# A change to a kernel

A Trainium2 kernel in raw Bass. Each change is traced through the code before it is run; then its result is given, and at the end why.

## The inputs

From the reference program:

~~~python
D_MODEL = 1024
BATCH = 1
SEQ = 256
DEPTH = 2
GRID_W = 64
CTX_LEN = 256
HEAD_DIM = 64
ROPE_BASE = 10000.0
NORM_EPS = 1e-6
GN_EPS = 1e-5
NEG_INF = -1e30
NA_HEADS = D_MODEL // HEAD_DIM // 2
NA_ROWS = 8
NA_COLS = 16
RET_HEADS = D_MODEL // HEAD_DIM // 2
RET_CHUNK = 128
W_A = NA_HEADS * HEAD_DIM
W_B = RET_HEADS * HEAD_DIM
AB_SPLITS = (W_A, 2 * W_A, 3 * W_A, 3 * W_A + W_B, 3 * W_A + 2 * W_B, 3 * W_A + 3 * W_B)
AB_IN = 3 * W_A + 4 * W_B
AB_OUT = W_A + W_B
SWA_Q_HEADS = D_MODEL // HEAD_DIM
SWA_KV_HEADS = 4
SWA_WINDOW = 128
SWA_Q_W = SWA_Q_HEADS * HEAD_DIM
SWA_KV_W = SWA_KV_HEADS * HEAD_DIM
SWA_IN = SWA_Q_W + 2 * SWA_KV_W
SWA_OUT = SWA_Q_W
PEER_HEADS = 8
PEER_KEYS = 128
PEER_EXPERTS = PEER_KEYS * PEER_KEYS
PEER_TOPK = 16
PEER_QDIM = 256
PEER_BLOCK = 128
kernel_name = 'hybrid_na_retention_swa_peer'
_drawn_inputs = setup_inputs
def setup_inputs(seed: int = 0) -> dict:
    key = jax.random.key(seed)
    ks = jax.random.split(key, 24)
    f32 = jnp.float32
    n_even = (DEPTH + 1) // 2
    n_odd = DEPTH // 2
    nrm = lambda k, shape, s: jax.random.normal(k, shape, f32) * s
    base_decay = jnp.log(-jnp.log1p(-jnp.power(2.0, -5.0 - jnp.arange(RET_HEADS, dtype=f32))))
    return {
        'x': nrm(ks[0], (BATCH, SEQ, D_MODEL), 1.0),
        'c': nrm(ks[1], (BATCH, D_MODEL), 1.0),
        'ctx': nrm(ks[2], (BATCH, CTX_LEN, D_MODEL), 1.0),
        'c_ctx': nrm(ks[3], (D_MODEL,), 1.0),
        'mod_w': nrm(ks[4], (DEPTH, D_MODEL, 6 * D_MODEL), D_MODEL ** -0.5),
        'mod_b': nrm(ks[5], (DEPTH, 6 * D_MODEL), 0.02),
        'norm1_g': 1.0 + nrm(ks[6], (DEPTH, D_MODEL), 0.02),
        'norm2_g': 1.0 + nrm(ks[7], (DEPTH, D_MODEL), 0.02),
        'ab_w_in': nrm(ks[8], (n_even, D_MODEL, AB_IN), D_MODEL ** -0.5),
        'ab_w_out': nrm(ks[9], (n_even, AB_OUT, D_MODEL), AB_OUT ** -0.5),
        'na_q_norm': 1.0 + nrm(ks[10], (n_even, HEAD_DIM), 0.02),
        'na_k_norm': 1.0 + nrm(ks[11], (n_even, HEAD_DIM), 0.02),
        'na_rpb': nrm(ks[12], (n_even, NA_HEADS, 2 * NA_ROWS - 1, 2 * NA_COLS - 1), 0.1),
        'ret_log_decay': base_decay[None, None, :] + nrm(ks[13], (n_even, 2, RET_HEADS), 0.05),
        'swa_w_in': nrm(ks[14], (n_odd, D_MODEL, SWA_IN), D_MODEL ** -0.5),
        'swa_w_out': nrm(ks[15], (n_odd, SWA_OUT, D_MODEL), SWA_OUT ** -0.5),
        'swa_q_norm': 1.0 + nrm(ks[16], (n_odd, HEAD_DIM), 0.02),
        'swa_k_norm': 1.0 + nrm(ks[17], (n_odd, HEAD_DIM), 0.02),
        'swa_sink': nrm(ks[18], (n_odd, SWA_Q_HEADS), 0.5),
        'peer_w_q': nrm(ks[19], (DEPTH, D_MODEL, PEER_HEADS * PEER_QDIM), D_MODEL ** -0.5),
        'peer_sub_keys': nrm(ks[20], (DEPTH, PEER_HEADS, 2, PEER_KEYS, PEER_QDIM // 2), (PEER_QDIM // 2) ** -0.5),
        'peer_u': nrm(ks[21], (DEPTH, PEER_EXPERTS, D_MODEL), D_MODEL ** -0.5),
        'peer_v': nrm(ks[22], (DEPTH, PEER_EXPERTS, D_MODEL), 0.5),
    }
def setup_inputs(seed=0):
    import zlib
    import numpy as np
    out = dict(_drawn_inputs(seed))
    spreads = {}
    factors = {'na_q_norm': 5.492,
     'na_k_norm': 4.765,
     'na_rpb': 3.386,
     'swa_q_norm': 8.0,
     'swa_k_norm': 8.0,
     'swa_sink': 8.0}
    for name, (base, spread) in spreads.items():
        noise = np.random.default_rng([zlib.crc32(name.encode()), seed]).standard_normal(out[name].shape)
        drawn = base * np.exp(spread * noise) if base else spread * noise
        out[name] = __import__('jax').numpy.asarray(drawn.astype(out[name].dtype))
    for name, factor in factors.items():
        out[name] = (out[name] * factor).astype(out[name].dtype)
    return out
~~~

## The kernel

This version passes the check below. Parts that the changes do not touch are left out, as marked.

~~~python
from contextlib import ExitStack
import numpy as np
import concourse.bass as bass
from concourse import mybir
ALU = mybir.AluOpType
ACT = mybir.ActivationFunctionType
AX = mybir.AxisListType.X
F32 = mybir.dt.float32
U32 = mybir.dt.uint32
P = 128
D = 1024
KC = D // P
TOK = 256
NT = 2 * TOK // P
HD = 64
# ... lines 16 to 18 left out
NEG = -1e30
LOWEST = -3.4e38
HEADS0 = 8
HEADS1, KV1 = 16, 4
BLK = 512
NW = 3
PH = 8
TOPK = 16
NU = 6
NV = 6
# ... lines 29 to 34 stand in the diff
T_IOTA = T_DIST + 2 * TOK
T_PERM = T_IOTA + TOPK
T_SUM4 = T_PERM + P
T_MASK = T_SUM4 + 2
T_END = T_MASK + 7 * P
def constant_table():
# ... lines 41 to 46 left out
    rope = np.concatenate([np.cos(ang), -np.sin(ang), np.sin(ang)], axis=1)
    t[:, T_ROPE:T_DIST] = rope.reshape(2, P, 96).transpose(1, 0, 2).reshape(P, 192)
# ... lines 49 to 56 stand in the diff
    t[8 * (n // 32) + 32 * (n // 8 % 4) + n % 8, T_PERM + n] = 1.0
    return t
# ... lines 59 to 71 left out
    total, at, out = sum(costs), 0.0, []
# ... lines 73 to 76 left out
def backbone(nc, a, out):
    with ExitStack() as ctx:
        def sb(name, shape, dt=F32):
            return ctx.enter_context(nc.sbuf_tensor(name, shape, dt))
        def sem(name):
            return ctx.enter_context(nc.semaphore(name))
        PASS = [(0, [2, 3]), (0, [0, 1]), (1, [0]), (1, [1])]
        NORM = [(0, [2, 3]), (0, [0, 1]), (1, [2, 3]), (1, [0]), (1, [1])]
        KIND0 = ["q", "k", "v", "rq", "rk", "rv", "gate"]
        UNITS, U_OF = [], []
        for l, tl in NORM:
            a0 = len(UNITS)
            if l == 0:
# ... lines 90 to 106 stand in the diff
        RET = [0, HEADS0, 3 * HEADS0]
        RMS = {k: n for n, k in enumerate([("n1", 0), ("n2", 0), ("n1", 1), ("n2", 1), ("n1", 2), ("n1", 3),
                                           ("n1", 4), ("n2", 2), ("n2", 3)])}
        ROW = {k: n for n, k in enumerate([(p, w) for p in range(4) for w in ("g1", "g2", "A2", "sh2")
                                           if (p, w) != (3, "g2")])}
        VEC = {"g1": 2, "sh2": 3, "A2": 4, "g2": 5}
        X = sb("resid", [P, NT, D])
        W = sb("wring", [P, NW, 2048])
        G2 = sb("g2_rows", [P, 2, D])
        TB = sb("table", [P, T_MASK])
        VC = sb("vec_cols", [P, P])
        MC = [sb(f"mod_cols{l}", [P, 48, 2]) for l in range(2)]
        SC = sb("silu_c", [P, KC, 32])
        gains = sb("gains", [P, 4, HD])
        LG = sb("log_gamma", [P, 4, 16])
# ... lines 122 to 127 stand in the diff
        TOPI = sb("top_idx", [P, 3, 16, TOPK], U32)
        IDX = sb("idx", [P, NR, TOPK], U32)
        BEST = sb("best", [P, NR, TOPK])
        EXPS = sb("exps", [P, NR, TOPK])
        EZ = sb("exp_sum", [P, 3, NR])
# ... lines 133 to 141 left out
        H2 = sb("h2", [P, 3, D])
        AR = sb("arena", [P, 18432])
        PS = ctx.enter_context(nc.psum_tensor("ps", [P, 8, 512], F32))
        ident = TB[:, T_ID:T_ID + P]
        perm = TB[:, T_PERM:T_SUM4]
        def view(a0, n, pattern, **k):
            return AR[:, a0:a0 + n].rearrange(pattern, **k)
        QA = view(0, 2048, "p (w c n) -> p w c n", w=2, c=4)
        KA = view(2048, 4096, "p (w c n) -> p w c n", w=2, c=4)
        VA = view(6144, 4096, "p (w t n) -> p w t n", w=2, t=NT)
        SK = view(0, 2048, "p (h n) -> p h n", h=16)
        K1T = view(2048, 2048, "p (c n) -> p c n", c=4)
        V1 = view(4096, 1024, "p (t n) -> p t n", t=NT)
        MASK = AR[:, 5120:5120 + 7 * P]
        Q1T = view(6144, 2048, "p (t c n) -> p t c n", t=2, c=8)
        O = view(10240, 2048, "p (t n) -> p t n", t=2)
        XN = O
        HT = view(12288, 2048, "p (k n) -> p k n", k=KC)
        M0 = 14336
# ... lines 161 to 163 left out
        PB = view(M0, 1024, "p (b n) -> p b n", b=2)
        PT = view(M0 + 1024, 1024, "p (b k n) -> p b k n", b=2, k=4)
        NB = view(M0 + 2048, 2048, "p (b t n) -> p b t n", b=2, t=2)
        ST = view(M0, 2048, "p (b w n) -> p b w n", b=2, w=2)
# ... lines 168 to 176 stand in the diff
            return PS[:, 6 if l == 0 and b >= 4 else b % 2, :]
        def MT(l):
            return PS[:, 7 if l == 0 else 5, :]
        QTB = view(M0, 512, "p (b n) -> p b n", b=2)
        ld_tab, ld_x, ld_row, ld_g = sem("ld_tab"), sem("ld_x"), sem("ld_row"), sem("ld_g")
        setup_t, setup_sc, sc_zero, dv = sem("setup_t"), sem("setup_sc"), sem("sc_zero"), sem("dve_chain")
        ld_mask = sem("ld_mask")
# ... lines 184 to 186 left out
        row_mm, row_ev = sem("row_mm"), sem("row_ev")
        n_ms, n_rt, n_rs = sem("n_ms"), sem("n_rt"), sem("n_rs")
        n1_xn, n1_tr, n1_ev = sem("n1_xn"), sem("n1_tr"), sem("n1_ev")
        pr_half, pr_mm, pr_free, pr_sq, pr_ms = sem("pr_half"), sem("pr_mm"), sem("pr_free"), sem("pr_sq"), sem("pr_ms")
# ... lines 191 to 196 stand in the diff
        op_tr, op_ev, op_half, op_mm, op_x = sem("op_tr"), sem("op_ev"), sem("op_half"), sem("op_mm"), sem("op_x")
        sk_in, n2_h, n2_tr, n2_ev = sem("sk_in"), sem("n2_h"), sem("n2_tr"), sem("n2_ev")
        pq_mm, pq_ev, ps_mm, tp_done = sem("pq_mm"), sem("pq_ev"), sem("ps_mm"), sem("tp_done")
# ... lines 200 to 204 left out
        v_used, tile_added, st_out = sem("v_used"), sem("tile_added"), sem("st_out")
        blocks = []
        def group(kind, l, n, b, split, freed):
            for half in range(2):
                blocks.append(((kind, n, b, half), kind, l, b, split, half, freed[half]))
        for n in range(4):
            group("mod", 0, 0, n, "K", [(mod_mm, 2 * n + 1), (mod_mm, 2 * n + 2)])
        def in_groups(j):
# ... lines 213 to 219 stand in the diff
                group("out", PASS[p][0], p, b, "K", [(op_half, o0 + nt * (b + 1)), (op_mm, o0 + nt * (b + 1))])
# ... lines 221 to 228 left out
        for n in range(12):
            group("mod", 1, 1, n, "K", [(mod_mm, 24 + 2 * n + 1), (mod_mm, 24 + 2 * n + 2)])
# ... lines 231 to 236 stand in the diff
            n = place[key]
            eng.wait_ge(w_in[n % NW], 16 * (n // NW + 1))
            return W[:, n % NW, :]
        def c_norm(j):
            return [2.0] + [0.5 * len(NORM[j][1])] * 4
# ... lines 242 to 249 stand in the diff
        def c_out(p):
            nt = len(PASS[p][1])
            return [1.8] + [0.5] * (2 * nt) + [6.8] * (2 * nt)
        def c_prep(p):
            nt = len(PASS[p][1])
            return [1.8] * 3 + [2.5] + [0.5] * (4 * nt) + [1.95 * nt] * 16 + [0.5]
        def table_of(*parts):
            out = {}
            for costs, first, last in parts:
                for s in spread(costs, first, last):
                    out[s] = out.get(s, 0) + 1
# ... lines 261 to 272 stand in the diff
                yield from s
# ... lines 274 to 283 left out
        def steps_at(T0, slot, steps):
            for _ in range(BESIDE[T0].get(slot, 0)):
                next(steps)
# ... lines 287 to 344 left out
        def _(pe):
            def turn(dst, src, n=P):
                return nc.tensor.transpose(dst, src, ident[0:n, 0:n])
            def ada(l, blocks_of_ada):
                for b in blocks_of_ada:
                    if l == 0 and b >= 5:
                        pe.wait_ge(mod_row, b)
                    for half in range(2):
                        w = w_wait(pe, ("mod", l, b, half)).rearrange("p (k n) -> p k n", n=512)
                        for q in range(4):
                            mm = nc.tensor.matmul(MP(l, b)[32 * q:32 * q + 32, :], SC[:, 4 * half + q, :], w[:, q, :],
                                                  start=half == 0, stop=half == 1, skip_group_check=True)
                        mm.then_inc(mod_mm, 1)
                        if half == 0 and b > blocks_of_ada[0]:
                            mod_turn(l, b - 1)
                        yield
                mod_turn(l, blocks_of_ada[-1])
                yield
# ... lines 363 to 371 left out
            def row(p, which):
                l, tl = PASS[p]
                c, v, n = tl[0] // 2, VEC[which], ROW[p, which]
                pe.wait_ge(mc_done, l + 2)
                if n:
                    pe.wait_ge(row_ev, n)
                for k in range(KC):
                    mm = nc.tensor.matmul(PS[:, 4 + k // 4, (k % 4) * P:(k % 4 + 1) * P],
                                          MC[l][:, v * KC + k, c:c + 1].broadcast_to([P, P]), ident, start=True, stop=True)
                mm.then_inc(row_mm, 1)
            def norm1(j):
                yield
                tl = NORM[j][1]
                nt = len(tl)
# ... lines 386 to 391 stand in the diff
                        pe.wait_ge(n1_ev, u - 1)
                    for kk in range(2):
                        for e in range(nt):
                            mm = turn(PS[:, 2 + m % 2, (kk * nt + e) * P:(kk * nt + e + 1) * P],
                                      XN[:, tl[e] % 2, (2 * m + kk) * P:(2 * m + kk + 1) * P])
                    mm.then_inc(n1_tr, 1)
# ... lines 398 to 407 stand in the diff
                        if u >= 3:
                            pe.wait_ge(pr_free, u - 2)
# ... lines 410 to 416 left out
                    if m >= u0 and UNITS[m][3] in TURNED:
                        n = turned[m]
                        pe.wait_ge(pr_qn, n + 1)
                        if n >= 2:
                            pe.wait_ge(pr_ev, n - 1)
                        for c in range(4):
# ... lines 423 to 471 stand in the diff
                        for c, kt in enumerate(kts):
                            val = VA[:, 0, kt, h * HD:(h + 1) * HD] if l == 0 else V1[:, kt, (h // 4) * HD:(h // 4 + 1) * HD]
# ... lines 474 to 479 stand in the diff
                pe.wait_ge(at_o, I_OF[p][1])
                pe.wait_ge(at_exp, I_OF[p][1])
# ... lines 482 to 506 left out
            def outp(p):
                l, tl = PASS[p]
# ... lines 509 to 516 stand in the diff
                    if n >= 2:
# ... lines 518 to 523 left out
                for u in range(2 * nt):
# ... lines 525 to 527 left out
                    for half in range(2):
# ... lines 529 to 532 left out
                        mm.then_inc((op_half, op_mm)[half], 1)
                    yield
            def prep(p):
# ... lines 536 to 542 stand in the diff
                pe.wait_ge(op_x, 2 * (t0 + nt))
# ... lines 544 to 603 left out
            turn(PS[:, 7, 0:16], W[0:16, 2, P:2 * P], 16).then_inc(setup_t, 1)
            pe.wait_ge(setup_sc, 1)
            for _ in chain(ada(0, range(4)), norm1(0), proj(0), beside(chain(attn(0), ret(0)), ada(0, range(4, 12))), outp(0)):
# ... lines 607 to 617 stand in the diff
                act.dma_start(NB[:, h % 2, :, 0:TOK], a["nab"][h].rearrange("(t p) n -> p t n", p=P)).then_inc(nb_in[h % 2], 16)
            def root(which, n, tl):
                act.wait_ge(n_ms, RMS[which, n] + 1)
                lo, hi = tl[0], tl[-1] + 1
                nc.scalar.activation(st[:, 2, lo:hi], st[:, 1, lo:hi], ACT.Sqrt).then_inc(n_rt, 1)
            def ada(l, bs):
                for b in bs:
                    yield
                    act.wait_ge(mod_mm, 24 * l + 2 * b + 2)
                    if b >= 2:
                        act.wait_ge(mod_tr, 12 * l + b - 1)
                    nc.scalar.activation(MR(l, b), MP(l, b), ACT.Copy).then_inc(mod_row, 1)
                    yield
                yield
            def norm1(j):
                l, tl = NORM[j]
                root("n1", j, tl)
                act.wait_ge(n_rs, RMS["n1", j] + 1)
                for t in tl:
                    nc.scalar.activation(XN[:, t % 2, :], X[:, t, :], ACT.Copy, scale=st[:, 3, t:t + 1]).then_inc(n1_xn, 1)
                yield
                for m in range(4):
# ... lines 640 to 645 stand in the diff
                        wd = 256 if UNITS[u][3] == "kv" else 512
                        act.wait_ge(pr_mm, u + 1)
# ... lines 648 to 658 left out
                    if m >= u0 and UNITS[m][3] in TURNED:
# ... lines 660 to 663 left out
                        if l == 0:
# ... lines 665 to 700 stand in the diff
                act.wait_ge(lg_done, 1)
# ... lines 702 to 722 left out
            def outp(p):
                l, tl = PASS[p]
                nt, t0 = len(tl), T_OF[p]
                yield
                for n in range(2 * nt):
                    t, q = tl[n // 2], n % 2
                    act.wait_ge(op_tr, 2 * t0 + n + 1)
                    if n == 0 and p < 3:
                        act.dma_start(SK, a["subk"][l]).then_inc(sk_in, 16)
                    nc.scalar.activation(HT[:, 4 * q:4 * q + 4, (t % 2) * P:(t % 2 + 1) * P],
                                         PS[:, 2 + n % 2, :].rearrange("p (c n) -> p c n", c=4), ACT.Copy).then_inc(op_ev, 1)
                    yield
                for u in range(2 * nt):
                    yield
# ... lines 737 to 777 left out
            def gathers(T0, T1_, steps):
                exps(8 * T0)
                exps(8 * T0 + 1)
                for slot in range(S1 * T0, S1 * T1_ + LAG):
                    if slot % TOPK == 0 and S1 * T0 < slot <= S1 * T1_:
# ... lines 783 to 789 stand in the diff
                    if slot % TOPK == 4 and 8 * T0 + 2 <= g < 8 * T1_:
                        exps(g)
                assert next(steps, "end") == "end"
# ... lines 793 to 802 left out
            nc.scalar.activation(LG[:, 0, :], LG[:, 3, :], ACT.Exp).then_inc(lg_e, 1)
            act.wait_ge(ld_x, 32)
            for _ in chain(ada(0, range(4)), norm1(0), proj(0), beside(chain(attn(0), ret(0)), ada(0, range(4, 12))), outp(0)):
# ... lines 806 to 816 stand in the diff
            def link(ins):
                count[0] += 1
                ins.then_inc(dv, 1)
                v.wait_ge(dv, count[0])
# ... lines 821 to 830 left out
            def row(dst, p, which):
                n = ROW[p, which]
                v.wait_ge(row_mm, n + 1)
                nc.vector.tensor_copy(dst, PS[:, 4:6, :].rearrange("p b n -> p (b n)")).then_inc(row_ev, 1)
# ... lines 835 to 846 left out
            def ada(l, bs):
                for _ in range(2 * len(bs)):
                    yield
                mod_cols(l, bs[0], bs[-1] + 1)
                yield
# ... lines 852 to 881 left out
            def heads(x):
                return x.rearrange("p (h d) -> p h d", d=HD)
# ... lines 884 to 894 left out
            def part_b(u):
# ... lines 896 to 941 left out
                for e in range(2):
                    if t < 2:
                        ins = nc.vector.tensor_tensor(q4[:, :, e, :], heads(T1[:, 0:256]), heads(T2[:, 0:256]), ALU.add)
                    else:
                        ins = nc.vector.tensor_copy(q4[:, :, e, :], heads(base))
# ... lines 947 to 967 stand in the diff
                            ins = nc.vector.tensor_reduce(neg_max, PS[:, i % 2, 0:nk], AX, ALU.max, negate=True)
                        else:
                            if i - 2 >= i0:
                                v.wait_ge(at_tr, i - 1)
                            if l == 0:
# ... lines 973 to 985 stand in the diff
                        nc.vector.tensor_copy(PT[:, m % 2, 0:nk // P, :], PS[:, 2 + m % 2, 0:nk].rearrange("p (k n) -> p k n", n=P))\
                          .then_inc(at_pT, 1)
                    if i - 2 >= i0:
# ... lines 989 to 1000 stand in the diff
                if n >= 1:
# ... lines 1002 to 1005 left out
            def ret(p):
# ... lines 1007 to 1039 left out
                for t in range(2):
                    oc = heads(OC[:, t, :])
                    link(nc.vector.tensor_tensor(oc, oc, gst[:, 3, t, :].unsqueeze(2).broadcast_to([P, 8, HD]), ALU.mult))
                    nc.vector.tensor_tensor(O[:, t, 512:1024], OC[:, t, :], O[:, t, 512:1024], ALU.mult).then_inc(rt_o, 1)
                v.wait_ge(rt_o, 2 * p + 2)
                yield
# ... lines 1046 to 1053 stand in the diff
                v.wait_ge(row_ev, ROW[p, "g1"] + 1)
                for u in range(2 * nt):
# ... lines 1056 to 1076 stand in the diff
                    v.wait_ge(u_dot, S1 * (t0 + nt - 3))
                rms("n2", p, tl, lambda t: H2[:, (t0 + tl.index(t)) % 3, :])
# ... lines 1079 to 1086 stand in the diff
                    yield
                for hp in range(17):
# ... lines 1089 to 1161 left out
            def add_tile(T):
# ... lines 1163 to 1170 left out
                ins.then_inc(tile_added, 1)
                v.wait_ge(tile_added, T + 1)
            def gathers(T0, T1_, steps):
# ... lines 1174 to 1180 stand in the diff
                        add_tile(slot // S1 - 1)
                    if slot >= S1 * T1_:
# ... lines 1183 to 1207 left out
            mod_cols(0, 0, 4)
            for _ in chain(n0, proj(0), beside(chain(attn(0), ret(0)), ada(0, range(4, 12))), outp(0)):
# ... lines 1210 to 1220 stand in the diff
def kernel(**inputs):
# ... lines 1222 to 1244 left out
~~~

## The check

Each version is built for the chip and then run in the instruction-level simulator with its race detector on. The run must end, and the outputs must be finite and agree with the reference within bounds. A version can fail by a data race, a semaphore race, a deadlock, NaN or inf, wrong values, a read of memory that it has not written, or a refusal by the build. The simulator fills memory that was never written with NaN and refuses most reads of bytes that still belong to an earlier tile. The race detector takes semaphore waits and drains, with what follows from them, as order. Queue order serves between TensorE's matmuls and transposes, except in the row-tile case below; on another engine it does not order a compute instruction's write after an earlier compute instruction's read, whatever the distance. It also counts as data races, when nothing orders them, two engines on one PSUM bank and 32-partition quadrant, reads included; two matmuls from different row tiles of one tiling mode into one bank and quadrant; and two Pool instructions in which different Q7 cores both read or both write the same 16 partitions, the cores being counted from each operand's start partition. A wait on an engine's compute instruction covers its earlier compute instructions. Most reads of SBUF or PSUM bytes last written under another tensor's name are refused, padding included.

## Change 1, to the kernel above

~~~diff
--- before.py
+++ after.py
@@ -29,6 +29,7 @@
 NR = 4
 PAIR = 2 * TOPK
 LAG = PAIR + 4
+ACT_AFTER, DVE_AFTER = 1, 2
 T_ID = 0
 T_ROPE = T_ID + P
 T_DIST = T_ROPE + 2 * 96
@@ -49,8 +50,8 @@
     i, j = np.arange(TOK)[None, :], np.arange(TOK)[:, None]
     t[:, T_DIST:T_DIST + 2 * TOK] = (i - j).reshape(2, P, TOK).transpose(1, 0, 2).reshape(P, 2 * TOK)
     out = np.abs(i - j) > WINDOW
-    t[:, T_MASK:T_MASK + P] = np.where(out, NEG, 0.0)[P:, :P]
-    t[:, T_MASK + 4 * P:T_MASK + 5 * P] = np.where(out, NEG, 0.0)[:P, P:]
+    t[:, T_MASK + 2 * P:T_MASK + 3 * P] = np.where(out, NEG, 0.0)[P:, :P]
+    t[:, T_MASK + 6 * P:T_END] = np.where(out, NEG, 0.0)[:P, P:]
     t[:, T_IOTA:T_PERM] = np.arange(TOPK)
     t[:, T_SUM4:T_MASK] = np.arange(P)[:, None] % 32 == np.arange(2)
     n = np.arange(P)
@@ -90,17 +91,24 @@
                 UNITS += [(0, g, t, k) for g, k in enumerate(KIND0) for t in tl]
             else:
                 UNITS += [(1, 2, t, "kv") for t in tl]
-                if tl[0] < 2:
-                    UNITS += [(1, g, t, "q") for g in range(2) for t in tl]
+                if tl[0] == 0:
+                    UNITS += [(1, g, 0, "q") for g in range(2)]
             U_OF.append((a0, len(UNITS)))
+        UNITS += [(1, g, 1, "q") for g in range(2)]
+        U_OF.append((U_OF[-1][1], len(UNITS)))
         NORMED, TURNED = ("q", "k", "kv"), ("q", "k", "kv", "rq", "rk")
         normed = [sum(u[3] in NORMED for u in UNITS[:n]) for n in range(len(UNITS) + 1)]
         turned = [sum(u[3] in TURNED for u in UNITS[:n]) for n in range(len(UNITS) + 1)]
         ITEMS, I_OF = [], []
-        for l, tl in PASS:
+        for l, heads_of, tl in ((0, HEADS0, [2, 3]), (0, HEADS0, [0, 1]), (1, HEADS1, [0]), (1, KV1, [0]), (1, HEADS1, [1])):
             a0 = len(ITEMS)
-            ITEMS += [(l, h, t) for h in range((HEADS0, HEADS1)[l]) for t in tl]
+            ITEMS += [(l, h, t) for h in range(heads_of) for t in tl]
             I_OF.append((a0, len(ITEMS)))
+        EARLY, LATE = 2, 3
+        LAST_I = [I_OF[n][1] for n in (0, 1, LATE, 4)]
+        J_OF = [0, 1, 3, 4, 5]
+        KEYS1 = [2, 3, 0, 1]
+        LATE_S = [(0, 1), (6, 7)]
         XN_OF = np.cumsum([0] + [len(tl) for _, tl in NORM]).tolist()
         T_OF = np.cumsum([0] + [len(tl) for _, tl in PASS]).tolist()
         TILE = [(l, t) for l, tl in PASS for t in tl]
@@ -122,6 +130,7 @@
         sink = sb("sink", [P, 2, HEADS1])
         st = sb("stats", [P, 4, NT])
         sums = sb("sums", [P, 3, 16])
+        late = sb("late_sums", [P, 4, 16])
         gst = sb("gn_stats", [P, 4, 2, 8])
         nst = sb("unit_stats", [P, 2, 3, 8])
         TOPV = sb("top_vals", [P, 3, 16, TOPK])
@@ -168,9 +177,10 @@
         DC = view(M0 + 2048, 1024, "p (w n) -> p w n", w=2)
         DT = view(M0 + 3072, 1024, "p (w n) -> p w n", w=2)
         OC = view(M0, 1024, "p (t n) -> p t n", t=2)
-        G1 = AR[:, M0:M0 + 1024]
+        G1 = [AR[:, M0:M0 + 1024] if p != 2 else AR[:, 8192:9216] for p in range(4)]
         YT = view(M0 + 1024, 1024, "p (b n) -> p b n", b=2)
-        ROWS2 = view(M0 + 2048, 2048, "p (w n) -> p w n", w=2)
+        A2 = [AR[:, M0 + 2048:M0 + 3072] if p != 2 else AR[:, 9216:10240] for p in range(4)]
+        SH2 = AR[:, M0 + 3072:M0 + 4096]
         def MR(l, b):
             return VB[:, b % 2, 0:512] if l == 0 else AR[:, M0 + 2048 + 512 * (b % 2):M0 + 2560 + 512 * (b % 2)]
         def MP(l, b):
@@ -191,6 +201,7 @@
         pr_rt, pr_qn, pr_tr, pr_ev, pr_gate = sem("pr_rt"), sem("pr_qn"), sem("pr_tr"), sem("pr_ev"), sem("pr_gate")
         at_s, at_max, at_exp, at_tr = sem("at_s"), sem("at_max"), sem("at_exp"), sem("at_tr")
         at_pT, at_pv, at_o = sem("at_pT"), sem("at_pv"), sem("at_o")
+        at_d, at_a = sem("at_d"), sem("at_a")
         nb_in = [sem(f"nb_in{i}") for i in range(2)]
         rt_arg, rt_exp, rt_dc, rt_s = sem("rt_arg"), sem("rt_exp"), sem("rt_dc"), sem("rt_s")
         rt_m, rt_pv, rt_var, rt_sd, rt_o = sem("rt_m"), sem("rt_pv"), sem("rt_var"), sem("rt_sd"), sem("rt_o")
@@ -213,7 +224,7 @@
             u0, u1 = U_OF[j]
             for g in dict.fromkeys(UNITS[u][1] for u in range(u0, u1)):
                 last = max(u for u in range(u0, u1) if UNITS[u][1] == g)
-                group("in", NORM[j][0], j, g, "K", [(pr_half, last + 1), (pr_mm, last + 1)])
+                group("in", UNITS[u0][0], j, g, "K", [(pr_half, last + 1), (pr_mm, last + 1)])
         def out_groups(p):
             nt, o0 = len(PASS[p][1]), 2 * T_OF[p]
             for b in range(2):
@@ -231,6 +242,7 @@
         for j in (2, 3, 4):
             in_groups(j)
         out_groups(2)
+        in_groups(5)
         out_groups(3)
         place = {b[0]: n for n, b in enumerate(blocks)}
         def w_wait(eng, key):
@@ -242,8 +254,8 @@
         def c_proj(j):
             u0, u1 = U_OF[j]
             return [7.2] * (u1 - u0) + [0.5] * 2
-        def c_attn(p):
-            i0, i1 = I_OF[p]
+        def c_attn(n):
+            i0, i1 = I_OF[n]
             return [2.9] * (i1 - i0) + [1.0] * 2
         def c_ret(p):
             return [4.0] * (HEADS0 + 1) + [2.0]
@@ -261,12 +273,13 @@
             return out
         S1 = TOPK * 8
         c1 = c_norm(1) + c_proj(1) + c_attn(1) + c_ret(1) + c_out(1) + c_prep(1)
-        c3 = c_attn(3) + c_out(3) + c_prep(3)
+        c2 = c_norm(3) + c_proj(3) + c_attn(EARLY) + [1.0] * 4
+        c3 = c_proj(5) + c_attn(4) + c_out(3) + c_prep(3)
         WINDOWS = [(0, 4), (4, 6)]
         READY = [3 + 1 + 4 * len(tl) + 5 for _, tl in PASS]
         BESIDE = {0: table_of((c_prep(0)[READY[0]:], 1, 19), (c1, 19, 14 * TOPK + 8),
                               ([3.4] * 24 + [1.0], 2 * S1, 3 * S1), (c_norm(2) + c_proj(2), 3 * S1, 3 * S1 + 24),
-                              (c_norm(3) + c_proj(3), 3 * S1 + LAG + 4, 4 * S1 - 10)),
+                              (c2, 3 * S1 + LAG + 4, 4 * S1 + LAG - 8)),
                   4: table_of((c_prep(2)[READY[2]:], 4 * S1 + 1, 4 * S1 + 13), (c3, 4 * S1 + 13, 4 * S1 + 6 * TOPK + 8))}
         def chain(*steps):
             for s in steps:
@@ -386,6 +399,8 @@
                 pe.wait_ge(n1_xn, XN_OF[j + 1])
                 pe.wait_ge(*[(mc_done, 1), (tp_done, 16), (tp_done, 32), (pr_ev, turned[U_OF[2][1]]),
                              (pr_ev, turned[U_OF[3][1]])][j])
+                if j == 4:
+                    pe.wait_ge(at_pT, I_OF[EARLY][1])
                 for m in range(4):
                     u = 4 * j + m
                     if m >= 2:
@@ -398,10 +413,16 @@
                     yield
             def proj(j):
                 u0, u1 = U_OF[j]
-                pe.wait_ge(n1_ev, 4 * j + 4)
+                pe.wait_ge(n1_ev, 4 * min(j, 4) + 4)
                 if j:
-                    pe.wait_ge(pq_ev, 16 * min(j, 2))
-                    pe.wait_ge(row_ev, ROW[min(j, 2) - 1, "sh2"] + 1)
+                    done = (0, 1, 2, 2, 2, 3)[j]
+                    pe.wait_ge(pq_ev, 16 * done)
+                    pe.wait_ge(tp_done, 16 * done)
+                    pe.wait_ge(row_ev, ROW[done - 1, "sh2"] + 1)
+                if j == 4:
+                    pe.wait_ge(at_max, I_OF[EARLY][1])
+                    pe.wait_ge(at_o, I_OF[EARLY][1])
+                    pe.wait_ge(row_ev, ROW[2, "sh2"] + 1)
                 for u in range(u0, u1 + 2):
                     if u < u1:
                         l, g, t, kind = UNITS[u]
@@ -423,49 +444,39 @@
                             mm = turn(PS[:, 2 + n % 2, c * P:(c + 1) * P], QN[:, n % 2, c * P:(c + 1) * P])
                         mm.then_inc(pr_tr, 1)
                     yield
-            def keep_busy(p):
-                if p == 2:
-                    nc.tensor.matmul(PS[:, 6, 0:TOK], ident, TB[:, T_DIST:T_DIST + TOK], start=True, stop=True)
-            def attn(p):
-                i0, i1 = I_OF[p]
-                j = [0, 1, 4, 4][p]
+            def keep_busy(bank):
+                nc.tensor.matmul(PS[:, bank, TOK:2 * TOK], ident, TB[:, T_DIST:T_DIST + TOK], start=True, stop=True)
+            def attn(n):
+                i0, i1 = I_OF[n]
+                j = J_OF[n]
                 pe.wait_ge(pr_ev, turned[U_OF[j][1]])
                 pe.wait_ge(pr_free, U_OF[j][1])
-                if p == 2:
-                    pe.wait_ge(tile_added, 4)
-                    pe.wait_ge(ld_mask, 16)
-                if p == 3:
-                    pe.wait_ge(tp_done, 48)
-                    pe.wait_ge(pq_ev, 48)
-                    pe.wait_ge(row_ev, ROW[2, "sh2"] + 1)
                 for i in range(i0, i1 + 2):
                     if i < i1:
                         l, h, t = ITEMS[i]
                         lo = HD * (h % 2)
                         if l == 0:
                             q, k = QA[lo:lo + HD, 0, h // 2, (t % 2) * P:(t % 2 + 1) * P], KA[lo:lo + HD, 0, h // 2, :]
+                            k = k[:, TOK:] if t >= 2 else k
                         else:
                             q, k = Q1T[lo:lo + HD, t, h // 2, :], K1T[lo:lo + HD, h // 4, :]
+                            k = k[:, 0:3 * P] if n == EARLY else k
                         if i >= 2:
                             pe.wait_ge(at_max if ITEMS[i - 2][2] < 2 else at_exp, i - 1)
-                        if t >= 2:
-                            mm = nc.tensor.matmul(PS[:, i % 2, 0:TOK], q, k[:, TOK:], start=True, stop=True)
-                        else:
-                            mm = nc.tensor.matmul(PS[:, i % 2, :], q, k, start=True, stop=True)
-                        mm.then_inc(at_s, 1)
-                    keep_busy(p)
+                        nk = {0: TOK, EARLY: 3 * P}.get(n, 2 * TOK)
+                        nc.tensor.matmul(PS[:, i % 2, 0:nk], q, k, start=True, stop=True).then_inc(at_s, 1)
                     if i0 <= i - 1 < i1:
                         m = i - 1
                         pe.wait_ge(at_exp, m + 1)
                         if m >= 2:
                             pe.wait_ge(at_pT, m - 1)
-                        for c in range(4 if ITEMS[m][2] < 2 else 2):
+                        for c in range({0: 2, EARLY: 3}.get(n, 4)):
                             mm = turn(PS[:, 2 + m % 2, c * P:(c + 1) * P], PB[:, m % 2, c * P:(c + 1) * P])
                         mm.then_inc(at_tr, 1)
                     if i - 2 >= i0:
                         m = i - 2
                         l, h, t = ITEMS[m]
-                        kts = [0, 1, 2, 3] if t < 2 else [2, 3]
+                        kts = {0: [2, 3], 1: [0, 1, 2, 3], EARLY: KEYS1[0:3], 4: KEYS1}[n]
                         pe.wait_ge(at_pT, m + 1)
                         if m >= 2:
                             pe.wait_ge(at_o, m - 1)
@@ -474,6 +485,45 @@
                             mm = nc.tensor.matmul(PS[:, 4 + m % 2, 0:HD], PT[:, m % 2, c, :], val,
                                                   start=c == 0, stop=c == len(kts) - 1)
                         mm.then_inc(at_pv, 1)
+                    yield
+            def attn_late():
+                i0, i1 = I_OF[LATE]
+                pe.wait_ge(pr_ev, turned[U_OF[4][1]])
+                pe.wait_ge(pr_free, U_OF[4][1])
+                pe.wait_ge(tile_added, 4)
+                for i in range(i0, i1 + 2):
+                    if i < i1:
+                        if i - 2 >= i0:
+                            pe.wait_ge(at_max, i - 1)
+                        keep_busy(LATE_S[i % 2][0])
+                        for e in range(4):
+                            h = 4 * (i - i0) + e
+                            lo = HD * (h % 2)
+                            mm = nc.tensor.matmul(PS[:, LATE_S[i % 2][e % 2], e // 2 * P:(e // 2 + 1) * P], Q1T[lo:lo + HD, 0, h // 2, :],
+                                                  K1T[lo:lo + HD, h // 4, 3 * P:4 * P], start=True, stop=True)
+                        mm.then_inc(at_s, 1)
+                    if i0 <= i - 1 < i1:
+                        m = i - 1
+                        pe.wait_ge(at_exp, m + 1)
+                        if m - 2 >= i0:
+                            pe.wait_ge(at_pT, m - 1)
+                        for e in range(4):
+                            mm = turn(PS[:, 2 + m % 2, e * P:(e + 1) * P], PB[:, m % 2, e * P:(e + 1) * P])
+                        mm.then_inc(at_tr, 1)
+                    if i - 2 >= i0:
+                        m = i - 2
+                        g = m - i0
+                        pe.wait_ge(at_pT, m + 1)
+                        for e in range(4):
+                            c = (g % 2) * 4 + e
+                            mm = nc.tensor.matmul(PS[:, 4 + g // 2, c * HD:(c + 1) * HD], PT[:, m % 2, e, :],
+                                                  V1[:, 1, g * HD:(g + 1) * HD], start=True, stop=True)
+                        mm.then_inc(at_pv, 1)
+                    yield
+            def rows2():
+                pe.wait_ge(at_o, I_OF[EARLY][1])
+                for which in ("g1", "g2", "A2", "sh2"):
+                    row(2, which)
                     yield
             def ret(p):
                 per = p + 1
@@ -509,8 +559,9 @@
                 nt, t0 = len(tl), T_OF[p]
                 if l == 0:
                     pe.wait_ge(rt_o, 2 * p + 2)
-                pe.wait_ge(at_o, I_OF[p][1])
-                row(p, "g1")
+                pe.wait_ge(at_o, LAST_I[p])
+                if p != 2:
+                    row(p, "g1")
                 yield
                 for n in range(2 * nt):
                     t, q = tl[n // 2], n % 2
@@ -536,7 +587,7 @@
                 l, tl = PASS[p]
                 nt, t0 = len(tl), T_OF[p]
                 for which in ("g2", "A2", "sh2"):
-                    if (p, which) in ROW:
+                    if p != 2 and (p, which) in ROW:
                         row(p, which)
                     yield
                 yield
@@ -607,11 +658,11 @@
                 pass
             rest = ready(0, prep(0))
             gathers(0, 4, chain(rest, norm1(1), proj(1), attn(1), ret(1), outp(1), prep(1),
-                                ada(1, range(12)), norm1(2), proj(2), norm1(3), proj(3)))
-            for _ in chain(norm1(4), proj(4), attn(2), outp(2)):
+                                ada(1, range(12)), norm1(2), proj(2), norm1(3), proj(3), attn(EARLY), rows2()))
+            for _ in chain(norm1(4), proj(4), attn_late(), outp(2)):
                 pass
             rest = ready(2, prep(2))
-            gathers(4, 6, chain(rest, attn(3), outp(3), prep(3)))
+            gathers(4, 6, chain(rest, proj(5), attn(4), outp(3), prep(3)))
         @block.scalar
         def _(act):
             def load_bias(h):
@@ -640,6 +691,10 @@
                     yield
             def proj(j):
                 u0, u1 = U_OF[j]
+                if j == 4:
+                    act.wait_ge(at_tr, I_OF[EARLY][1])
+                if j == 5:
+                    act.wait_ge(ps_mm, 48)
                 for u in range(u0, u1 + 2):
                     if u < u1 and UNITS[u][3] in NORMED:
                         n = normed[u]
@@ -665,36 +720,55 @@
                             dst = (QA[:, int(kind == "rq"), :, e * P:(e + 1) * P] if kind in ("q", "rq")
                                    else KA[:, int(kind == "rk"), :, t * P:(t + 1) * P])
                         else:
-                            dst = Q1T[:, t, 4 * g:4 * g + 4, :] if kind == "q" else K1T[:, :, t * P:(t + 1) * P]
+                            dst = Q1T[:, t, 4 * g:4 * g + 4, :] if kind == "q" else K1T[:, :, (t + 2) % 4 * P:((t + 2) % 4 + 1) * P]
                         nc.scalar.activation(dst, PS[:, 2 + n % 2, :].rearrange("p (c n) -> p c n", c=4), ACT.Copy,
                                              scale=HD ** -0.5 if kind in ("q", "rq") else 1.0).then_inc(pr_ev, 1)
                     yield
-            def attn(p):
-                i0, i1 = I_OF[p]
-                l = PASS[p][0]
-                j = [0, 1, 4, 4][p]
+            def attn(n):
+                i0, i1 = I_OF[n]
+                l = ITEMS[i0][0]
+                j = J_OF[n]
                 act.wait_ge(pr_free, U_OF[j][1])
                 act.wait_ge(pr_ms, normed[U_OF[j][1]])
                 if l == 0:
                     nc.scalar.activation(O[:, :, 512:1024], O[:, :, 512:1024], ACT.Silu).then_inc(pr_gate, 1)
-                if p == 1:
+                if n == 1:
                     act.wait_ge(pr_qn, turned[U_OF[j][1]])
                     load_bias(0)
                     load_bias(1)
                 for i in range(i0, i1 + 2):
                     if i < i1:
                         _, h, t = ITEMS[i]
-                        nk = TOK if t >= 2 else 2 * TOK
+                        nk = {0: TOK, EARLY: 3 * P}.get(n, 2 * TOK)
                         act.wait_ge(at_max, i + 1)
                         if t >= 2 and i - 2 >= i0:
                             act.wait_ge(at_tr, i - 1)
-                        if p == 1 and t == 0 and 1 <= h < HEADS0 - 1:
+                        if n == 1 and t == 0 and 1 <= h < HEADS0 - 1:
                             load_bias(h + 1)
                         if l == 1:
                             nc.scalar.activation(sums[:, 2, i % 16:i % 16 + 1], sink[:, 0, h:h + 1], ACT.Exp, bias=sums[:, 1, i % 16:i % 16 + 1])
-                        nc.scalar.activation(PB[:, i % 2, 0:nk], PS[:, i % 2, 0:nk] if t >= 2 else PB[:, i % 2, :], ACT.Exp,
+                        nc.scalar.activation(PB[:, i % 2, 0:nk], PS[:, i % 2, 0:nk] if t >= 2 else PB[:, i % 2, 0:nk], ACT.Exp,
                                              scale=1.0 if t >= 2 else -1.0, bias=sums[:, 1, i % 16:i % 16 + 1],
                                              accum_out=sums[:, 0, i % 16:i % 16 + 1]).then_inc(at_exp, 1)
+                    yield
+            def attn_late():
+                i0, i1 = I_OF[LATE]
+                for i in range(i0, i1 + 2):
+                    if i < i1:
+                        act.wait_ge(at_max, i + 1)
+                        for e in range(4):
+                            h = 4 * (i - i0) + e
+                            ins = nc.scalar.activation(PB[:, i % 2, e * P:(e + 1) * P], PB[:, i % 2, e * P:(e + 1) * P], ACT.Exp,
+                                                       scale=-1.0, bias=late[:, 0, h:h + 1], accum_out=late[:, 1, h:h + 1])
+                        ins.then_inc(at_exp, 1)
+                        g = i - i0
+                        if g % 2:
+                            act.wait_ge(at_d, g // 2 + 1)
+                            a = late[:, 2, 8 * (g // 2):8 * (g // 2) + 8]
+                            nc.scalar.activation(a, a, ACT.Exp).then_inc(at_a, 1)
+                    yield
+            def rows2():
+                for _ in range(4):
                     yield
             def ret(p):
                 dist = TB[:, T_DIST:T_DIST + 2 * TOK]
@@ -783,7 +857,7 @@
                         g = slot // TOPK - 1
                         act.wait_ge(u_dot, slot)
                         nc.scalar.activation(av_[:, 1, g % 2, :], av_[:, 0, g % 2, :], ACT.Gelu).then_inc(act_done, 1)
-                    steps_at(T0, slot, steps)
+                    steps_at(T0, slot - ACT_AFTER, steps)
                     if slot % PAIR == 2 and S1 * T0 + PAIR < slot < S1 * T1_ + PAIR:
                         spread_out(slot // PAIR - 1)
                     g = slot // TOPK + 1
@@ -806,11 +880,11 @@
                 pass
             rest = ready(0, prep(0))
             gathers(0, 4, chain(rest, norm1(1), proj(1), attn(1), ret(1), outp(1), prep(1),
-                                ada(1, range(12)), norm1(2), proj(2), norm1(3), proj(3)))
-            for _ in chain(norm1(4), proj(4), attn(2), outp(2)):
+                                ada(1, range(12)), norm1(2), proj(2), norm1(3), proj(3), attn(EARLY), rows2()))
+            for _ in chain(norm1(4), proj(4), attn_late(), outp(2)):
                 pass
             rest = ready(2, prep(2))
-            gathers(4, 6, chain(rest, attn(3), outp(3), prep(3)))
+            gathers(4, 6, chain(rest, proj(5), attn(4), outp(3), prep(3)))
         @block.vector
         def _(v):
             count = [0]
@@ -947,21 +1021,25 @@
                 ins.then_inc(pr_qn, 1)
             def proj(j):
                 u0, u1 = U_OF[j]
+                if j == 4:
+                    v.wait_ge(at_pv, I_OF[EARLY][1])
                 for u in range(u0, u1 + 2):
                     if u < u1 and UNITS[u][3] in NORMED:
                         part_a(u)
                     if u0 <= u - 1 < u1:
                         part_b(u - 1)
                     yield
-            def attn(p):
-                i0, i1 = I_OF[p]
-                l = PASS[p][0]
-                if p == 1:
+            def attn(n):
+                i0, i1 = I_OF[n]
+                l = ITEMS[i0][0]
+                if n == 1:
                     link(nc.vector.memset(NB[:, :, :, TOK:2 * TOK], 0.0))
+                if n == EARLY:
+                    v.wait_ge(ld_mask, 16)
+                nk = {0: TOK, EARLY: 3 * P}.get(n, 2 * TOK)
                 for i in range(i0, i1 + 2):
                     if i < i1:
                         _, h, t = ITEMS[i]
-                        nk = TOK if t >= 2 else 2 * TOK
                         v.wait_ge(at_s, i + 1)
                         neg_max = sums[:, 1, i % 16:i % 16 + 1]
                         if t >= 2:
@@ -973,13 +1051,12 @@
                                 v.wait_ge(nb_in[h % 2], 16 * (h // 2 + 1))
                                 bias, least = NB[:, h % 2, t, :], 3.4e38
                             else:
-                                bias, least = MASK[:, 3 * P * (1 - t):3 * P * (1 - t) + 4 * P], sink[:, 1, h:h + 1]
-                            ins = nc.vector.tensor_tensor_reduce(PB[:, i % 2, :], PS[:, i % 2, :], bias, -1.0, least,
+                                bias, least = MASK[:, 3 * P:6 * P] if n == EARLY else MASK[:, 0:4 * P], sink[:, 1, h:h + 1]
+                            ins = nc.vector.tensor_tensor_reduce(PB[:, i % 2, 0:nk], PS[:, i % 2, 0:nk], bias, -1.0, least,
                                                                  ALU.add, ALU.min, neg_max)
                         ins.then_inc(at_max, 1)
                     if i0 <= i - 1 < i1:
                         m = i - 1
-                        nk = TOK if ITEMS[m][2] >= 2 else 2 * TOK
                         v.wait_ge(at_tr, m + 1)
                         if m >= 2:
                             v.wait_ge(at_pv, m - 1)
@@ -989,12 +1066,68 @@
                         m = i - 2
                         _, h, t = ITEMS[m]
                         v.wait_ge(at_pv, m + 1)
-                        if l == 1:
-                            link(nc.vector.tensor_tensor(sums[:, 0, m % 16:m % 16 + 1], sums[:, 0, m % 16:m % 16 + 1], sums[:, 2, m % 16:m % 16 + 1], ALU.add))
-                        link(nc.vector.reciprocal(sums[:, 2, m % 16:m % 16 + 1], sums[:, 0, m % 16:m % 16 + 1]))
-                        nc.vector.tensor_scalar(O[:, t % 2, h * HD:(h + 1) * HD], PS[:, 4 + m % 2, 0:HD], sums[:, 2, m % 16:m % 16 + 1],
-                                                None, ALU.mult).then_inc(at_o, 1)
-                    yield
+                        total = sums[:, 0, m % 16:m % 16 + 1]
+                        into = O[:, t % 2, h * HD:(h + 1) * HD]
+                        if n == EARLY:
+                            nc.vector.tensor_tensor(total, total, sums[:, 2, m % 16:m % 16 + 1], ALU.add)
+                            nc.vector.tensor_copy(into, PS[:, 4 + m % 2, 0:HD]).then_inc(at_o, 1)
+                        else:
+                            if l == 1:
+                                link(nc.vector.tensor_tensor(total, total, sums[:, 2, m % 16:m % 16 + 1], ALU.add))
+                            link(nc.vector.reciprocal(sums[:, 2, m % 16:m % 16 + 1], total))
+                            nc.vector.tensor_scalar(into, PS[:, 4 + m % 2, 0:HD], sums[:, 2, m % 16:m % 16 + 1],
+                                                    None, ALU.mult).then_inc(at_o, 1)
+                    yield
+            def attn_late():
+                i0, i1 = I_OF[LATE]
+                for i in range(i0, i1 + 2):
+                    if i < i1:
+                        g = i - i0
+                        v.wait_ge(at_s, i + 1)
+                        if i - 2 >= i0:
+                            v.wait_ge(at_tr, i - 1)
+                        for e in range(4):
+                            h = 4 * g + e
+                            ins = nc.vector.tensor_tensor_reduce(PB[:, i % 2, e * P:(e + 1) * P],
+                                                                 PS[:, LATE_S[i % 2][e % 2], e // 2 * P:(e // 2 + 1) * P],
+                                                                 MASK[:, 6 * P:7 * P], -1.0, sums[:, 1, h:h + 1],
+                                                                 ALU.add, ALU.min, late[:, 0, h:h + 1])
+                        ins.then_inc(at_max, 1)
+                        if g % 2:
+                            w = slice(8 * (g // 2), 8 * (g // 2) + 8)
+                            v.wait_ge(at_max, i + 1)
+                            nc.vector.tensor_tensor(late[:, 2, w], late[:, 0, w], sums[:, 1, w], ALU.subtract).then_inc(at_d, 1)
+                    if i0 <= i - 1 < i1:
+                        m = i - 1
+                        v.wait_ge(at_tr, m + 1)
+                        if m - 2 >= i0:
+                            v.wait_ge(at_pv, m - 1)
+                        nc.vector.tensor_copy(PT[:, m % 2, :, :], PS[:, 2 + m % 2, :].rearrange("p (k n) -> p k n", n=P))\
+                          .then_inc(at_pT, 1)
+                    if i - 2 >= i0 and (i - 2 - i0) % 2:
+                        e = (i - 2 - i0) // 2
+                        w = slice(8 * e, 8 * e + 8)
+                        old = late[:, 2, w].unsqueeze(2).broadcast_to([P, 8, HD])
+                        o = heads(O[:, 0, 512 * e:512 * e + 512])
+                        v.wait_ge(at_a, e + 1)
+                        nc.vector.tensor_tensor(o, o, old, ALU.mult)
+                        link(nc.vector.tensor_tensor(late[:, 3, w], sums[:, 0, w], late[:, 2, w], ALU.mult))
+                        link(nc.vector.tensor_tensor(late[:, 3, w], late[:, 3, w], late[:, 1, w], ALU.add))
+                        v.wait_ge(at_pv, i - 1)
+                        nc.vector.reciprocal(late[:, 3, w], late[:, 3, w])
+                        link(nc.vector.tensor_tensor(o, o, heads(PS[:, 4 + e, :]), ALU.add))
+                        nc.vector.tensor_tensor(o, o, late[:, 3, w].unsqueeze(2).broadcast_to([P, 8, HD]), ALU.mult).then_inc(at_o, 2)
+                    yield
+            def rows2():
+                row(G1[2], 2, "g1")
+                yield
+                v.wait_ge(tile_added, 2)
+                row(G2[:, 0, :], 2, "g2")
+                yield
+                row(A2[2], 2, "A2")
+                yield
+                row(SH2, 2, "sh2")
+                yield
             def decay_arg(p, h):
                 dist = TB[:, T_DIST:T_DIST + 2 * TOK]
                 n = HEADS0 * p + h
@@ -1046,8 +1179,9 @@
             def outp(p):
                 l, tl = PASS[p]
                 nt, t0 = len(tl), T_OF[p]
-                v.wait_ge(at_tr, I_OF[p][1])
-                row(G1, p, "g1")
+                v.wait_ge(at_tr, LAST_I[p])
+                if p != 2:
+                    row(G1[p], p, "g1")
                 yield
                 for n in range(2 * nt):
                     yield
@@ -1056,21 +1190,21 @@
                     b, t = u // nt, tl[u % nt]
                     v.wait_ge(op_mm, 2 * t0 + u + 1)
                     xs = X[:, t, b * BLK:(b + 1) * BLK]
-                    link(nc.vector.tensor_tensor(YT[:, u % 2, :], PS[:, u % 2, :], G1[:, b * BLK:(b + 1) * BLK], ALU.mult))
+                    link(nc.vector.tensor_tensor(YT[:, u % 2, :], PS[:, u % 2, :], G1[p][:, b * BLK:(b + 1) * BLK], ALU.mult))
                     nc.vector.tensor_tensor(xs, xs, YT[:, u % 2, :], ALU.add).then_inc(op_x, 1)
                     v.wait_ge(op_x, 2 * t0 + u + 1)
                     yield
             def prep(p):
                 l, tl = PASS[p]
                 nt, t0 = len(tl), T_OF[p]
-                if (p, "g2") in ROW:
-                    if p == 2:
-                        v.wait_ge(tile_added, 2)
-                    row(G2[:, (0, 1, 0)[p], :], p, "g2")
-                yield
-                row(ROWS2[:, 0, :], p, "A2")
-                yield
-                row(ROWS2[:, 1, :], p, "sh2")
+                if p < 2:
+                    row(G2[:, p, :], p, "g2")
+                yield
+                if p != 2:
+                    row(A2[p], p, "A2")
+                yield
+                if p != 2:
+                    row(SH2, p, "sh2")
                 yield
                 v.wait_ge(row_ev, ROW[p, "sh2"] + 1)
                 if t0 + nt > 3:
@@ -1079,8 +1213,8 @@
                 for e, t in enumerate(tl):
                     h2 = H2[:, (t0 + e) % 3, :]
                     link(nc.vector.scalar_tensor_tensor(out=h2, in0=X[:, t, :], scalar=st[:, 3, t:t + 1],
-                                                        in1=ROWS2[:, 0, :], op0=ALU.mult, op1=ALU.mult))
-                    nc.vector.tensor_tensor(h2, h2, ROWS2[:, 1, :], ALU.add).then_inc(n2_h, 1)
+                                                        in1=A2[p], op0=ALU.mult, op1=ALU.mult))
+                    nc.vector.tensor_tensor(h2, h2, SH2, ALU.add).then_inc(n2_h, 1)
                 v.wait_ge(n2_h, t0 + nt)
                 yield
                 for n in range(4 * nt):
@@ -1174,7 +1308,7 @@
                 route(8 * T0)
                 route(8 * T0 + 1)
                 for slot in range(S1 * T0, S1 * T1_ + LAG):
-                    steps_at(T0, slot, steps)
+                    steps_at(T0, slot - DVE_AFTER, steps)
                     if slot % TOPK == 1 and S1 * T0 + TOPK < slot <= S1 * T1_ + 1:
                         weigh(slot // TOPK - 1)
                     if slot % S1 == LAG and slot - S1 >= S1 * T0 and slot < S1 * T1_:
@@ -1210,11 +1344,11 @@
                 pass
             rest = ready(0, prep(0))
             gathers(0, 4, chain(rest, norm1(1), proj(1), attn(1), ret(1), outp(1), prep(1),
-                                ada(1, range(12)), norm1(2), proj(2), norm1(3), proj(3)))
-            for _ in chain(norm1(4), proj(4), attn(2), outp(2)):
+                                ada(1, range(12)), norm1(2), proj(2), norm1(3), proj(3), attn(EARLY), rows2()))
+            for _ in chain(norm1(4), proj(4), attn_late(), outp(2)):
                 pass
             rest = ready(2, prep(2))
-            gathers(4, 6, chain(rest, attn(3), outp(3), prep(3)))
+            gathers(4, 6, chain(rest, proj(5), attn(4), outp(3), prep(3)))
 _INS = ["x", "c", "ctx", "c_ctx", "mod_w", "mod_b", "norm1_g", "norm2_g", "ab_w_in", "ab_w_out", "na_q_norm",
         "na_k_norm", "ret_log_decay", "swa_w_in", "swa_w_out", "swa_q_norm", "swa_k_norm", "swa_sink",
         "peer_w_q"]
~~~

### Trace

1. Hunks in order.
- `ACT_AFTER`, `DVE_AFTER`: step offsets.
- Masks move to blocks 2 and 6.
- `UNITS`: the q units of tile 1 become `U_OF[5]`. `ITEMS` gains EARLY and LATE.
- New tile `late`.
- `G1[2]` = AR 8192:9216, `A2[2]` = 9216:10240, `SH2` = M0+3072.
- Semaphores `at_d`, `at_a`.
- `in_groups(5)` after `out_groups(2)`.
- Costs `c2`, `c3`, `BESIDE`.
- PE: new waits in `norm1`, `proj`; `attn(n)`; `attn_late` (banks 0, 1, 6, 7, 2/3, 4/5); `rows2`; `outp` and `prep` skip pass-2 rows.
- ACT: `proj` waits, rotated K1T columns, `attn_late`, offset 1.
- DVE: EARLY left unnormalised, `attn_late`, `rows2`, offset 2.

2. Indices. Units: 0–13, 14–27, 28–29, 30–32, 33, 34–35. Items: 0–15, 16–31, EARLY 32–47, LATE 48–51, last 52–67. `LAST_I` = [16, 32, 52, 68]. In EARLY `i % 16 == h`, so `sums[:, 1, h]` read in LATE belongs to head h.

3. Step counts. `c2` = 5+5+18+4; `norm1(3)`, `proj(3)`, `attn(EARLY)`, `rows2` yield 5, 5, 18, 4 where printed. `c3` starts 4+18. The last table slot is at most 512+36−8 = 540; the loop reaches 547, so DVE reaches table slot 545 and consumes every step.

4. Keys and masks. `(t + 2) % 4` orders K1T as tiles 2, 3, 0, 1, equal to `KEYS1`. EARLY uses three blocks and `MASK[:, 3P:6P]`, all zero. Tile 1 uses `MASK[:, 0:4P]` = 0, 0, mask, 0, the mask falling on tile-0 keys. LATE uses `K1T[..., 3P:4P]`, `V1[:, 1]` and block 6. DVE, the only printed reader, waits `ld_mask` 16 in EARLY. The line that issues the load is left out.

5. Arithmetic. `late0` = min(−s, −old max) = −new max. Exp of `late0 − sums1` is exp(old − new) ≤ 1. The sum is `sums0·a + late1`, the sink term being already in `sums0`. The output is (o·a + PV)/sum, the correct merge.

6. Does `XN = O` clobber the partial result? EARLY writes `O[:, 0]`. `norm1(4)` has tl = [1] and writes `XN[:, 1]`. The PE reads of `XN[:, 0]` in `norm1(3)` precede the matmul that `at_pv` signals. The two halves stay disjoint.

7. Row tiles in LATE. e = 0..3 gives `lo` 0, 64, 0, 64 and bank `LATE_S[i % 2][e % 2]`. Banks 0 and 6 take only rows 0–63, banks 1 and 7 only rows 64–127. The Trainium skill, PSUM — Partial Sum Buffer, forbids different row tiles on one bank at once; none share one here. `keep_busy` is a full 128-row matmul into columns 256:512, another tiling mode, in PE queue order.

8. Bank reuse in LATE. i=48: banks 0/1 after `pr_free` 34. i=49: banks 6/7 after `tile_added` 4; the gather lines that use them are left out. i=50 and 51 wait `at_max` 49 and 50, each raised by the last of four reduces, before `keep_busy`. Transposes m=48, 49 follow `pr_ev`; m=50, 51 wait `at_pT` 49, 50. PV: g=0, 1 fill bank 4, g=2, 3 bank 5, each matmul `start=True, stop=True` on its own 64 columns, so cleared bits lose nothing. DVE reads bank 4 at i=51 after `at_pv` 50 while PE writes bank 5, and bank 5 at i=53 after `at_pv` 52.

9. DVE neighbours. In EARLY the unlinked add on `total` is covered by the next copy's `at_o`. PE waits `at_o` 48 and `at_max` 48 in `proj(4)`, and DVE's wait on `at_s` 49 inherits both, which orders `sums0`, `sums1` and `O[:, 0]` before LATE. The subtract follows `v.wait_ge(at_max, i + 1)`. `o·old` is covered by the next `link`. `reciprocal` follows a `link` and is covered by the linked add before the final multiply. `late1` from ACT is covered by `at_a`, raised after the group's Exps. Each op takes at most one PSUM input.

10. Counts. `at_d` and `at_a` reach 1 at g=1, 2 at g=3. `at_o` goes 48→50→52. `outp(2)` waits 52. `attn(4)` at m=52 waits 51, a value stepped over; one engine increments, and PE has already seen 52, so no second increment can meet it. The skill's overview gives compute increments as 1 and states no refusal of 2; this stays a small risk.

11. EARLY against `proj(4)` in the M0 region. ACT waits `at_tr` 48 before writing there, DVE waits `at_pv` 48, `norm1(4)` waits `at_pT` 48 for banks 2/3, PE waits `row_ev` 12 for banks 4/5. `rows2` on PE waits `at_o` 48 first. Row numbers 8–11, then 12–14, keep their order.

12. Early rows. AR 8192:10240 held `VA[:, 1]`, read by PE in layer 0 and covered by `row_mm`; Q1T ends at 8192. `G2[:, 0]` is written after `tile_added` 2, reached at slot 292. `SH2` must survive until `prep(2)`: PB, PT and YT end at M0+2048, and the projection buffers are defined in lines left out.

13. Removed blocks. The `p == 3` waits (`tp_done` 48, `pq_ev` 48, `row_ev` 12) return in `proj(5)` through `done = 3`. ACT adds `ps_mm` 48 for QTB at M0. `tile_added` 4 moved to `attn_late`; EARLY uses banks 0–5 only. `proj(5)` needs tile 1's HT columns intact; `outp(2)` writes `(t % 2) * P` = columns 0:128. The HT lines of `norm1` and `prep` are left out. The ring order in 2, 3, 4, out 2, in 5, out 3 matches PE's order.

14. Can the offsets deadlock? ACT's Gelu at slot g needs `u_dot` g. DVE before that runs table slot g−3 at most, which ACT ran at g−2. `weigh` at DVE slot g+1 needs that Gelu; ACT's preceding step, table g−2, needs DVE slot g, already past. `add_tile` at slots 164, 292, 420 comes after table slot x−2; whether PE blocks at x−1 depends on its gather loop, left out. In `rows2` PE waits for a DVE copy two slots later, where DVE has no dots left.

15. Weighing. No printed line shows a fault. Open points, all in unseen lines: HT columns for `proj(5)`, survival of `SH2`, the time of the mask load, PE's gather order; besides these, the increment of 2. The riskiest new access is the LATE score matmul into banks 6/7, closed by `pe.wait_ge(tile_added, 4)` and `pe.wait_ge(at_max, i - 1)`. The version is expected to pass.

Verdict before the run: it passes the check (chance of passing: 64 in 100).

### Result

The version passed the check. It also gave the right result on a Trainium2 chip.

## Why change 1 passed

A near version failed with a data race:

~~~text
PsumBankConflict: PSUM bank conflict (core 0): DVE READ(ps) and the earlier PE WRITE(ps) both use PSUM bank 7, partitions 0-31, and nothing orders them: the earlier instruction is PE instruction #2780 and engine DVE is only synchronized with PE instructions through #2779.
Prior Instruction I-10228 :  PE Matmult out=[dt.float32@ps_set+3840:[[4096, 128], [1, 256]]] in=[dt.float32@table_set+320:[[978, 128], [1, 256]], dt.float32@table_set:[[978, 128], [1, 128]]] start_tensor_calc=True stop_tensor_calc=True tile_size=(128, 128) tile_position=(0, 0) 
[cut]
~~~

From that version to this one:

~~~diff
--- before.py
+++ after.py
@@ -445,6 +445,6 @@
                         mm.then_inc(pr_tr, 1)
                     yield
-            def keep_busy():
-                nc.tensor.matmul(PS[:, 7, TOK:2 * TOK], ident, TB[:, T_DIST:T_DIST + TOK], start=True, stop=True)
+            def keep_busy(bank):
+                nc.tensor.matmul(PS[:, bank, TOK:2 * TOK], ident, TB[:, T_DIST:T_DIST + TOK], start=True, stop=True)
             def attn(n):
                 i0, i1 = I_OF[n]
@@ -496,4 +496,5 @@
                         if i - 2 >= i0:
                             pe.wait_ge(at_max, i - 1)
+                        keep_busy(LATE_S[i % 2][0])
                         for e in range(4):
                             h = 4 * (i - i0) + e
@@ -502,5 +503,4 @@
                                                   K1T[lo:lo + HD, h // 4, 3 * P:4 * P], start=True, stop=True)
                         mm.then_inc(at_s, 1)
-                    keep_busy()
                     if i0 <= i - 1 < i1:
                         m = i - 1
~~~

The weakest place is the filler matmul `keep_busy` in `attn_late`: nobody reads its result, but it occupies a PSUM bank that VectorE reads for scores. By the check's rule and the Trainium skill, PSUM — Partial Sum Buffer, two engines on one bank and quadrant collide even on disjoint columns.

Here `keep_busy(LATE_S[i % 2][0])` stands after `pe.wait_ge(at_max, i - 1)` and before the four score matmuls. For items 50 and 51 the wait ends VectorE's reads of item i−2 in that bank. The later `mm.then_inc(at_s, 1)` covers the filler, since the skill states that matmuls complete in program order, so `v.wait_ge(at_s, i + 1)` orders the reduces after it.

The near version ran `keep_busy()` after `mm.then_inc(at_s, 1)`, always into bank 7. The message names that matmul: offset 3840 = 7·512 + 256, 256 columns, table offset 320 = `T_DIST`. VectorE was synchronized through #2779 and the filler is #2780, directly after the matmul carrying `at_s`. Odd items use banks 6 and 7, so the reader is likely a `tensor_tensor_reduce` of item 49, on columns below 256.

The original kernel also issued its filler after `at_s`, but into bank 6, while attention used banks 0 to 5.

The trace in hindsight. Step 8 decided the bank reuse, placing the `at_max` waits 49 and 50 before `keep_busy`. No step stated the other half: that `at_s`, raised after the filler, orders it before VectorE's read. Step 7 closed the filler against TensorE only, and step 15 named the score matmul as riskiest. Steps 4, 8, 12, 13 and 14 rested on left-out lines. The result settles the HT columns, the survival of `SH2`, the mask load and the gather order. `then_inc(at_o, 2)` built and gave the right result on the chip, although the skill lists compute increments as 1.

To carry over. When a change moves scores into new PSUM banks, check every matmul that touches those banks in a 32-partition quadrant that another engine reads, unread fillers included: each must be ordered after the last reader there and before the next one, as here by standing after the wait on the last reader and before the increment that releases the next, whatever columns it writes.
